# A change to a kernel

A Trainium2 kernel in raw Bass. Each change is traced through the code before it is run; then its result is given, and at the end why.

## The inputs

From the reference program:

~~~python
D_MODEL = 1024
BATCH = 1
SEQ = 256
DEPTH = 1
DEC_BATCH = 8
DEC_SEQ = 1
PAST_LEN = 2048
PAGE_SIZE = 128
A_GROUPS = ((128, 1), (512, 4), (2048, 16))
N_A_GROUPS = len(A_GROUPS)
A_HEADS = 8
A_HEAD_DIM = 64
A_ROT_DIM = A_HEAD_DIM // 4
A_BAND = 128
A_SCALE = A_HEAD_DIM ** -0.5
ROPE_THETA = 500000.0
R_HEADS = 4
R_QK_DIM = D_MODEL // R_HEADS
R_V_DIM = 2 * R_QK_DIM
R_CHUNK = 128
R_THETA = 10000.0
D_FF = ((8 * D_MODEL // 3 + 127) // 128) * 128
EPS = 1e-6
NEG = -1e30
A_QKV_W = N_A_GROUPS * A_HEADS * A_HEAD_DIM
R_QK_W = R_HEADS * R_QK_DIM
R_V_W = R_HEADS * R_V_DIM
SPLIT_SIZES = (A_QKV_W, A_QKV_W, A_QKV_W, R_QK_W, R_QK_W, R_V_W, R_V_W, D_MODEL, D_MODEL)
SPLIT_POINTS = tuple(sum(SPLIT_SIZES[:i + 1]) for i in range(len(SPLIT_SIZES) - 1))
D_IN = sum(SPLIT_SIZES)
kernel_name = 'hybrid_dilated_retention_macaron_step'
_drawn_inputs = setup_inputs
def setup_inputs(seed: int = 0) -> dict:
    key = jax.random.key(seed)
    ks = jax.random.split(key, 19)
    f32 = jnp.float32
    def nrm(k, shape, scale):
        return jax.random.normal(k, shape, f32) * scale
    def gain(k, n):
        return 1.0 + 0.05 * jax.random.normal(k, (DEPTH, n), f32)
    kv_tail = (2, A_HEADS, A_HEAD_DIM)
    return {
        'x_prompt': nrm(ks[0], (BATCH, SEQ, D_MODEL), 1.0),
        'x_sample': nrm(ks[1], (DEC_BATCH, DEC_SEQ, D_MODEL), 1.0),
        'cache_kv_a0': nrm(ks[2], (DEPTH, DEC_BATCH, min(A_GROUPS[0][0], PAST_LEN)) + kv_tail, 1.0),
        'cache_kv_a1': nrm(ks[3], (DEPTH, DEC_BATCH, min(A_GROUPS[1][0], PAST_LEN)) + kv_tail, 1.0),
        'cache_kv_a2': nrm(ks[4], (DEPTH, DEC_BATCH, min(A_GROUPS[2][0], PAST_LEN)) + kv_tail, 1.0),
        'state_ret': nrm(ks[5], (DEPTH, DEC_BATCH, R_HEADS, R_QK_DIM, R_V_DIM), 0.5),
        'ffn1_norm': gain(ks[6], D_MODEL),
        'ffn1_in': nrm(ks[7], (DEPTH, D_MODEL, 2 * D_FF), D_MODEL ** -0.5),
        'ffn1_out': nrm(ks[8], (DEPTH, D_FF, D_MODEL), D_FF ** -0.5),
        'mix_norm': gain(ks[9], D_MODEL),
        'w_in': nrm(ks[10], (DEPTH, D_MODEL, D_IN), D_MODEL ** -0.5),
        'a_q_norm': gain(ks[11], A_HEAD_DIM),
        'a_k_norm': gain(ks[12], A_HEAD_DIM),
        'w_pa': nrm(ks[13], (DEPTH, A_HEADS * A_HEAD_DIM, D_MODEL), (A_HEADS * A_HEAD_DIM) ** -0.5),
        'w_pb': nrm(ks[14], (DEPTH, R_V_W, D_MODEL), R_V_W ** -0.5),
        'w_o': nrm(ks[15], (DEPTH, D_MODEL, D_MODEL), D_MODEL ** -0.5),
        'ffn2_norm': gain(ks[16], D_MODEL),
        'ffn2_in': nrm(ks[17], (DEPTH, D_MODEL, 2 * D_FF), D_MODEL ** -0.5),
        'ffn2_out': nrm(ks[18], (DEPTH, D_FF, D_MODEL), D_FF ** -0.5),
    }
def setup_inputs(seed=0):
    import zlib
    import numpy as np
    out = dict(_drawn_inputs(seed))
    spreads = {}
    factors = {'a_q_norm': 8.0, 'ffn2_norm': 3.014}
    for name, (base, spread) in spreads.items():
        noise = np.random.default_rng([zlib.crc32(name.encode()), seed]).standard_normal(out[name].shape)
        drawn = base * np.exp(spread * noise) if base else spread * noise
        out[name] = jnp.asarray(drawn.astype(out[name].dtype))
    for name, factor in factors.items():
        out[name] = (out[name] * factor).astype(out[name].dtype)
    return out
~~~

## The kernel

This version passes the check below. Parts that the changes do not touch are left out, as marked.

~~~python
from contextlib import ExitStack
import numpy as np
import concourse.bass as bass
from concourse import mybir
F32 = mybir.dt.float32
F32R = mybir.dt.float32r
ALU = mybir.AluOpType
ACT = mybir.ActivationFunctionType
AX = mybir.AxisListType
P = 128
D = 1024
KD = D // P
S = 256
B = 8
# ... lines 15 to 23 left out
RH, RQ, RV = 4, 256, 512
# ... lines 25 to 113 left out
def trunk_step(nc, xT, tables, gains, w16, w11, cache0, cache1, cache2, state_in,
               yT, kT_out, v_out, ret_out, kv0_out, kv1_out, kv2_out, state_out):
    caches, kv_outs = (cache0, cache1, cache2), (kv0_out, kv1_out, kv2_out)
    with ExitStack() as ctx:
# ... lines 118 to 234 left out
        qk_sq_done, qk_ms_psum, qk_rms_done, qk_rinv_done = (
            sem("qk_sq_done"), sem("qk_ms_psum"), sem("qk_rms_done"), sem("qk_rinv_done"))
# ... lines 237 to 242 left out
        os_psum, os_out = sem("os_psum"), sem("os_out")
# ... lines 244 to 272 left out
        def load_half(act, q, j, it=0):
# ... lines 274 to 277 left out
        def hi_half(act, q, j, it=0):
# ... lines 279 to 283 left out
        def lo_half(dve, q, j, it=0):
# ... lines 285 to 288 left out
        def act_ahead(act, q, j, it=0):
# ... lines 290 to 296 left out
        def dve_ahead(dve, q, j, it=0):
# ... lines 298 to 304 left out
        def pe_wait_half(pe, q, j, it=0):
            pe.wait_ge(lo_done, 4 * q + j + 1 + 4 * it)
        def pe_wait_acc(pe, ph, local, keep, it=0):
# ... lines 308 to 315 left out
        def pe_wide_half(pe, ph, qq, j, it=0, wait_x=None, between=None):
# ... lines 317 to 325 left out
        def pe_fo_quad(pe, ph, m, bank, it=0):
# ... lines 327 to 336 left out
        def dve_sum_square(dve, r, m, it=0):
# ... lines 338 to 343 left out
        def act_square(act, r, m, it=0):
# ... lines 345 to 377 left out
        def act_fi_quad(act, ph, qq, it=0):
# ... lines 379 to 388 left out
        def dve_fi_quad(dve, ph, qq, it=0):
# ... lines 390 to 401 left out
        def pool_fi_quad(pool, ph, qq, it=0):
# ... lines 403 to 413 left out
        def act_fo_quad(act, ph, m, it=0, norm=None):
# ... lines 415 to 421 left out
        def dve_add_x(dve, ph, m, factor, bank, it=0):
# ... lines 423 to 425 left out
        def dve_fo_quad(dve, ph, m, it=0, norm=None):
# ... lines 427 to 526 left out
            if h:
                dve.wait_ge(o_psum, h)
            nc.vector.tensor_tensor(a_dec[:, 0:S], bank4[:, 0:S], decay(h, 0, S), ALU.mult).then_inc(adec_done, 1)
            nc.vector.tensor_tensor(a_dec[:, S:S + P], bank4[:, S:S + P], decay(h, 0, P),
                                    ALU.mult).then_inc(adec_done, 1)
        def pe_ret_o(pe, h):
            pe.wait_ge(adec_done, 2 * h + 2)
            if h:
                pe.wait_ge(snew_out, 2 * h)
            for e in range(4):
                out = aux67[:, e // 2, (e % 2) * S:(e % 2 + 1) * S]
                cols = slice(h * RV + e * P, h * RV + (e + 1) * P)
                nc.tensor.matmul(out, v_ret[:, 0, cols], a_dec[:, 0:S], start=True, stop=False)
                last = nc.tensor.matmul(out[:, P:S], v_ret[:, 1, cols], a_dec[:, S:S + P], start=False, stop=True)
            last.then_inc(o_psum, 1)
        def act_ret_o(act, h):
            act.wait_ge(o_psum, h + 1)
            if h:
                act.wait_ge(ob_done, h)
            src = aux67[:].rearrange("p c (e f) -> p (c e) f", e=2)
            nc.scalar.activation(o_ret[:], src, ACT.Copy).then_inc(o_out, 1)
            nc.scalar.activation(o_sq[:], src, ACT.Square).then_inc(osq_done, 1)
        def dve_ret_sum(dve, h):
            dve.wait_ge(osq_done, h + 1)
            if h:
                dve.wait_ge(oms_psum, h)
            nc.vector.tensor_reduce(o_sum[:], o_sq[:].rearrange("p e f -> p f e"), AX.X, ALU.add).then_inc(osum_done, 1)
        def pe_ret_sum(pe, h):
            pe.wait_ge(osum_done, h + 1)
            pe.wait_ge(kdec_done, 2 * h + 2)
            nc.tensor.matmul(bank5[:, 0:S], ones, o_sum[:], start=True, stop=True).then_inc(oms_psum, 1)
        def act_ret_rms(act, h):
            act.wait_ge(oms_psum, h + 1)
            if h:
                act.wait_ge(ob_done, h)
            nc.scalar.activation(o_rms[:], bank5[:, 0:S], ACT.Sqrt, bias=eps, scale=1.0 / RV).then_inc(orms_done, 1)
        def dve_ret_norm(dve, ph, h):
            dve.wait_ge(orms_done, h + 1)
            nc.vector.reciprocal(o_rms[:], o_rms[:]).then_inc(orinv_done, 1)
            dve.wait_ge(orinv_done, h + 1)
            nc.vector.tensor_tensor(o_ret[:], o_ret[:], o_rms[:].unsqueeze(1).to_broadcast([P, 4, S]),
                                    ALU.mult).then_inc(on_done, 1)
            dve.wait_ge(on_done, h + 1)
            dve.wait_ge(out_of["dve"], ph.out0 + 4 * h + 4)
            nc.vector.tensor_tensor(ob[:, 4 * h:4 * h + 4, 0:S], ob[:, 4 * h:4 * h + 4, 0:S], o_ret[:],
                                    ALU.mult).then_inc(ob_done, 1)
        def pe_ret_state(pe, h):
            pe.wait_ge(kdec_done, 2 * h + 2)
            pe.wait_ge(osq_done, h + 1)
            for p in range(2):
                for c in range(2):
                    last = nc.tensor.matmul(aux67[:, p], k_dec[:, c, p * P:(p + 1) * P],
                                            v_ret[:, c, h * RV:(h + 1) * RV], start=c == 0, stop=c == 1)
            last.then_inc(snew_psum, 1)
        def act_ret_state(act, h):
            act.wait_ge(snew_psum, h + 1)
            if h:
                act.wait_ge(ret_stored, 16 * h)
            for p in range(2):
                nc.scalar.activation(s_new[:, p], aux67[:, p], ACT.Copy).then_inc(snew_out, 1)
        def act_gr_tile(act, ph, t):
            act.wait_ge(pe_half, 4 * ph.q0 + t + 1)
            if t >= 2:
                act.wait_ge(out_of["dve"], ph.out0 + t - 1)
            nc.scalar.activation(sig[:, t % 2], acc[t % 4][:, 0:T], ACT.Sigmoid).then_inc(sig_done, 1)
        def dve_gr_tile(dve, ph, t):
            dve.wait_ge(sig_done, t + 1)
            nc.vector.tensor_tensor(ob[:, t], sig[:, t % 2], acc[t % 4][:, 0:T], ALU.mult).then_inc(out_of["dve"], 1)
        def qk_tile(t, it):
            return qk[:, t] if not moving(it) else qk[:, bass.ds(t + 4 * it, 1)].squeeze(1)
        def act_qk_evac(act, ph, qq, j, it=0):
            t = 4 * qq + j
            act.wait_ge(pe_half, 4 * ph.q0 + t + 1 + 4 * it)
            if t >= 2:
                act.wait_ge(qk_ms_psum, t - 1 + 4 * it)
            nc.scalar.activation(qk_sq[:, j % 2], acc[j][:, 0:T], ACT.Square).then_inc(qk_sq_done, 1)
            col = 3 * KD + (0 if t < AT else 1)
            nc.scalar.activation(qk_tile(t, it), acc[j][:, 0:T], ACT.Copy,
                                 scale=gain[:, col:col + 1]).then_inc(out_of["act"], 1)
        def pe_qk_ms(pe, t, it=0):
# ... lines 607 to 614 stand in the diff
                             start=True, stop=True).then_inc(qk_ms_psum, 1)
        def act_qk_rms(act, quad, it=0):
            act.wait_ge(qk_ms_psum, 4 * quad + 4 + 4 * it)
            if quad:
                act.wait_ge(qk_rinv_done, quad + it)
            nc.scalar.activation(qk_rms[:], bank7[:, 128:128 + T], ACT.Sqrt, bias=eps,
                                 scale=1.0 / AE).then_inc(qk_rms_done, 1)
        def dve_qk_rinv(dve, quad, it=0):
            dve.wait_ge(qk_rms_done, quad + 1 + it)
            if quad:
                dve.wait_ge(qk_spread, 4 * quad + 4 * it)
            nc.vector.reciprocal(qk_rinv[:], qk_rms[:]).then_inc(qk_rinv_done, 1)
        def pe_qk_rot(pe, ph, t, it=0):
            pe.wait_ge(out_of["act"], ph.out0 + t + 1 + 4 * it)
            if t:
                pe.wait_ge(qk_sin, t + 4 * it)
            nc.tensor.matmul(bank4[:, 0:T], turn, qk_tile(t, it), start=True, stop=True).then_inc(qk_rot_psum, 1)
        def pool_qk_rot(pool, ph, t):
            pool.wait_ge(out_of["act"], ph.out0 + t + 1)
            nc.gpsimd.tensor_tensor(rot_c[:, t % 2], qk[:, t], const("cos_a"), ALU.mult).then_inc(qk_cos, 1)
            pool.wait_ge(qk_sin, t + 1)
            pool.wait_ge(qk_cos, t + 1)
            nc.gpsimd.tensor_tensor(qk[:, t], rot_c[:, t % 2], rot_s[:, t % 2], ALU.add).then_inc(qk_turned, 1)
        def dve_qk_sin(dve, t, it=0):
            dve.wait_ge(qk_rot_psum, t + 1 + 4 * it)
            if t >= 2:
                dve.wait_ge(qk_turned, t - 1 + 4 * it)
            nc.vector.tensor_tensor(rot_s[:, t % 2], bank4[:, 0:T], const("sin_a"), ALU.mult).then_inc(qk_sin, 1)
        def pe_qk_spread(pe, t, it=0):
            pe.wait_ge(qk_rinv_done, t // 4 + 1 + it)
            if t:
                pe.wait_ge(qk_done, t + 4 * it)
            j = t % 4
            rows = slice(32 * j, 32 * j + 32)
            nc.tensor.matmul(bank5[:, 0:T], const("spread")[rows], qk_rinv[rows], start=True, stop=True).then_inc(qk_spread, 1)
        def dve_qk_norm(dve, t, it=0):
            dve.wait_ge(qk_spread, t + 1 + 4 * it)
            dve.wait_ge(qk_turned, t + 1 + 4 * it)
            nc.vector.tensor_tensor(qk_tile(t, it), qk_tile(t, it), bank5[:, 0:T], ALU.mult).then_inc(qk_done, 1)
        def sp_state_load(sp, b, h, it=0):
            src = state_in[bass.ds(b + it, 1), h].squeeze(0) if moving(it) else state_in[b + it, h]
            src = src.rearrange("(p r) e -> p (r e)", r=2)
            if b:
                sp.wait_ge(state_stored[h], 16 * b + 16 * it)
            sp.dma_start(state[:, h], src).then_inc(state_in_sem[h], 16)
        def sp_state_store(sp, b, h, it=0):
            sp.wait_ge(os_psum, 4 * b + h + 1 + 4 * it)
            dst = state_out[b + it, h] if not moving(it) else state_out[bass.ds(b + it, 1), h].squeeze(0)
            sp.dma_start(dst.rearrange("(p r) e -> p (r e)", r=2), state[:, h]).then_inc(state_stored[h], 16)
        def act_pick(act, b, it=0):
            if b:
                act.wait_ge(vb_psum, RH * b + RH * it)
            nc.scalar.activation(picked[0:PICK], pick[0:PICK, bass.ds(b + it, 1)] if moving(it) else
                                 pick[0:PICK, b:b + 1], ACT.Copy).then_inc(picked_done, 1)
        def pe_state_v(pe, b, h, it=0):
            s = 4 * b + h
            pe.wait_ge(picked_done, b + 1 + it)
            if s:
                pe.wait_ge(state_new, 2 * s + 8 * it)
            nc.tensor.matmul(bank6[:, :], picked[0:PICK, 0:1].to_broadcast([PICK, P]),
                             vr_hl[0:PICK, h * RV:(h + 1) * RV], start=True, stop=True).then_inc(vb_psum, 1)
        def act_state(act, b, h, it=0):
            act.wait_ge(state_in_sem[h], 16 * (b + 1) + 16 * it)
            g0 = TABLES["gamma"][0] + h
            nc.scalar.activation(state[:, h], state[:, h], ACT.Copy, scale=tab[:, g0:g0 + 1]).then_inc(state_scaled, 1)
        def dve_state(dve, b, h, it=0):
            s = 4 * b + h
            dve.wait_ge(state_scaled, s + 1 + 4 * it)
            dve.wait_ge(vb_psum, s + 1 + 4 * it)
            for p in range(2):
                half = state[:, h, p * RV:(p + 1) * RV]
                nc.vector.scalar_tensor_tensor(half, bank6[:, :], kr_s[:, 2 * h + p, bass.ds(b + it, 1)] if moving(it) else kr_s[:, 2 * h + p, b:b + 1], half,
                                               ALU.mult, ALU.add).then_inc(state_new, 1)
        def pe_state_o(pe, b, h, it, e):
            s = 4 * b + h
            if e == 0:
                pe.wait_ge(state_new, 2 * s + 2 + 8 * it)
                if s:
                    pe.wait_ge(os_out, s + 4 * it)
            c = 32 * (h % 2) + B * e
            for p in range(2):
                last = nc.tensor.matmul(bank7[:, c:c + B], state[:, h, p * RV + e * P:p * RV + (e + 1) * P],
                                        qr_s[:, 2 * h + p], start=p == 0, stop=p == 1)
            if e == 3:
                last.then_inc(os_psum, 1)
        def act_state_o(act, b, h, it=0):
            s = 4 * b + h
            act.wait_ge(os_psum, s + 1 + 4 * it)
            own = bank7[:, 32 * (h % 2):32 * (h % 2) + 32].rearrange("p (e b) -> p e b", e=4)
            if moving(it):
                src, dst = (v[:, :, bass.ds(b + it, 1)].squeeze(2) for v in (own, o_s[:, 4 * h:4 * h + 4]))
            else:
                src, dst = own[:, :, b], o_s[:, 4 * h:4 * h + 4, b]
            nc.scalar.activation(dst, src, ACT.Copy).then_inc(os_out, 1)
# ... lines 709 to 916 left out
        fi1, fo1, p_qr, p_kr, p_vr, p_gr, p_qk, p_v, p_gb, p_pb, p_ga, p_pa, p_wo, fi2, fo2 = phases
# ... lines 918 to 921 left out
        ATT_AT = 7
# ... lines 923 to 925 left out
        def _(sp):
# ... lines 927 to 936 left out
            for g in (2, 1, 0):
# ... lines 938 to 940 left out
                for a in range(0, n, ROWS):
                    if a + ROWS < n:
                        pieces.append((dst, src, a, ROWS))
# ... lines 944 to 977 left out
            with sp.Fori(0, p_qk.quads) as it:
# ... lines 979 to 981 left out
            for b in range(p_qk.quads, B):
# ... lines 983 to 997 left out
                    sp.wait_ge(pe_half, 4 * q + 2)
                    roll_more(sp, 1)
            paced = 4 * fi2.q0
            while done < len(pieces):
                sp.wait_ge(pe_half, paced)
                roll_more(sp, 1)
                paced += 3
            sp.wait_ge(rolled, 16 * len(pieces))
            sp.wait_ge(qks_out, 6)
            sp.wait_ge(vs_out, AT)
            for g in range(G):
                w = caches[g].shape[1]
                sp.dma_start(kv_outs[g][:, w - 1, 0:AW], k_s[0:B, g * AW:(g + 1) * AW]).then_inc(stored, 16)
                sp.dma_start(kv_outs[g][:, w - 1, AW:2 * AW], v_s[0:B, g * AW:(g + 1) * AW]).then_inc(stored, 16)
            for m in range(KD):
                sp.wait_ge(out_of["dve"], fo2.out0 + m + 1)
                sp.dma_start(yT[:, m], x[:, m]).then_inc(stored, 16)
            sp.wait_ge(stored, 16 * STORES)
            sp.wait_ge(ret_stored, 16 * RH)
        @block.scalar
        def _(act):
            for j in range(4):
                load_half(act, 0, j)
            for m in range(KD):
                if m % (KD // 2) == 0:
                    act.wait_ge(x_in[2 * m // KD], 16)
                act_square(act, 0, m)
            act.wait_ge(const_in, 32)
            for j in range(2):
                hi_half(act, 0, j)
            act_norm(act, 0)
            for j in range(2, 4):
                hi_half(act, 0, j)
            for j in range(3):
                act.wait_ge(lo_done, j + 1)
                load_half(act, 1, j)
            def ffn(fi, fo, norm):
                act_fi_quad(act, fi, 0)
                with act.Fori(0, fi.quads - 3) as it:
                    act_fi_quad(act, fi, 1, it)
                for qq in range(fi.quads - 2, fi.quads):
                    act_fi_quad(act, fi, qq)
                with act.Fori(0, fo.quads // 2 - 1) as it:
                    for m in range(2):
                        act_fo_quad(act, fo, m, 2 * it, norm)
                for m in range(fo.quads - 2, fo.quads):
                    act_fo_quad(act, fo, m, 0, norm)
            ffn(fi1, fo1, 1)
            for which, ph in enumerate((p_qr, p_kr)):
                for qq in range(ph.quads):
                    act_rr_quad(act, ph, qq, which)
            for t in range(16):
                act_ahead(act, p_vr.q0 + t // 4, t % 4)
                act_v_tile(act, p_vr, t)
                if t:
                    act_v_small(act, p_vr, t - 1)
            act_v_small(act, p_vr, 15)
            act.wait_ge(tab_in, 16)
            act.wait_ge(rr_done, 2 * RH)
            act.wait_ge(rr_pool, 6 * RH)
            nc.scalar.activation(qr_s[:], qr[:, :, S:T], ACT.Copy).then_inc(rs_copied, 1)
            nc.scalar.activation(kr_s[:], kr[:, :, S:T], ACT.Copy).then_inc(rs_copied, 1)
            act.wait_ge(cleared, 2)
            act.wait_ge(vrs_out, 16)
            nc.scalar.activation(vr_hl[0:B], vs_ret[0:B], ACT.Copy).then_inc(vr_hi, 1)
            nc.scalar.activation(pick[0:PICK], const("pick", PICK), ACT.Copy).then_inc(pick_done, 1)
            act.wait_ge(pick_done, 1)
            act_pick(act, 0)
            for h in range(RH):
                for j in range(4):
                    if j == 0:
                        act_ret_k(act, h)
                    if j == 1:
                        act_ret_o(act, h)
                    if j == 2:
                        act_ret_state(act, h)
                    if j == 3:
                        act_ret_rms(act, h)
                    act_gr_tile(act, p_gr, 4 * h + j)
                    act_ahead(act, p_gr.q0 + h, j)
# ... lines 1078 to 1090 stand in the diff
            with act.Fori(0, AT // 4 - 1) as it:
                qk_quad(1, it)
            with act.Fori(0, AT // 4) as it:
                qk_quad(AT // 4, it)
# ... lines 1095 to 1108 stand in the diff
                    act_v_small(act, p_v, i)
                if t == 9:
                    act.wait_ge(os_out, B * RH)
                    nc.scalar.activation(o_s2[:], o_s[:], ACT.Square).then_inc(small_act, 1)
                if t == 10:
                    act.wait_ge(small_pe, 1)
                    nc.scalar.activation(os_sum[:].rearrange("p h b -> p (h b)"), bank4[:, 0:RH * B], ACT.Sqrt,
                                         bias=eps, scale=1.0 / RV).then_inc(small_act, 1)
                for n in QS_TURNED.get(t, ()):
                    act_samples_rows(act, n)
            def split_ob(h):
                nc.scalar.activation(obh[:, 4 * h:4 * h + 4], ob[:, 4 * h:4 * h + 4], ACT.Copy).then_inc(ob_hi, 1)
            act.wait_ge(small_step, 4)
            for h in range(RH):
                act.wait_ge(state_stored[h], 16 * B)
            split_ob(0)
            for t in range(KD):
                if t == 0:
                    act_v_small(act, p_v, AT - 1)
                for i in range(3 * t, 3 * t + 3):
                    if i % 2:
                        act_dec_q(act, i)
                act_ahead(act, p_gb.q0 + t // 4, t % 4)
                if t < 3:
                    split_ob(t + 1)
                act.wait_ge(pe_half, 4 * p_gb.q0 + t + 1)
                act.wait_ge(ob_split, 1 + t // 4)
                nc.scalar.activation(gate_b[:, t], acc[t % 4][:, 0:T], ACT.Sigmoid).then_inc(out_of["act"], 1)
            def att(i):
                if i >= 1:
                    turned_copy(act, i - 1, 0)
                if i < 16:
                    act_exp(act, i)
                    act_prob(act, i)
                if i >= 1:
                    act_pv(act, i - 1)
            def split_oa(n):
                act.wait_ge(att_out, 4 * n + 4)
                nc.scalar.activation(oah[:, n], oa[:, n], ACT.Copy).then_inc(oa_hi, 1)
            for i in range(16):
                if i == 0:
                    act_dec_exp(act)
                if i >= ATT_AT:
                    att(i - ATT_AT)
                act_ahead(act, p_pb.q0 + i // 4, i % 4)
                if i == 1:
                    act_dec_turn(act)
            act.wait_ge(dec_dve, DEC_DVE)
            for t in range(KD):
                att(16 - ATT_AT + t)
                act_ahead(act, p_ga.q0 + t // 4, t % 4)
                act.wait_ge(pe_half, 4 * p_ga.q0 + t + 1)
                nc.scalar.activation(gate_a[:, t], acc[t % 4][:, 0:T], ACT.Sigmoid).then_inc(out_of["act"], 1)
                for n in OA_SPLIT.get(t, ()):
                    split_oa(n)
            for j in range(4):
                for m in (2 * j, 2 * j + 1):
                    act.wait_ge(merge_done, m + 1)
                    nc.scalar.activation(hh[:, m], merge[:, m % 2], ACT.Copy).then_inc(merge_hi, 1)
                act_ahead(act, p_pa.q0, j)
            for m in range(KD):
                act.wait_ge(out_of["dve"], p_wo.out0 + m + 1)
                act_square(act, 2, m)
                if m < 3:
                    act_samples_rows(act, 3 + m)
                if m == KD - 1:
                    act_norm(act, 2)
                act_ahead(act, p_wo.q0 + m // 4, m % 4)
            ffn(fi2, fo2, None)
        @block.vector
        def _(dve):
            for m in range(KD):
                dve_sum_square(dve, 0, m)
            dve.wait_ge(const_in, 32)
            for n in range(2):
                dve.wait_ge(x_in[n], 16)
            lo_half(dve, 0, 0)
            lo_half(dve, 0, 1)
            dve_norm(dve, 0)
            lo_half(dve, 0, 2)
# ... lines 1189 to 1229 left out
            def qk_quad(qq, it=0):
                for j in range(4):
# ... lines 1232 to 1240 left out
                    dve_ahead(dve, p_qk.q0 + qq, j, it)
# ... lines 1242 to 1245 left out
            with dve.Fori(0, p_qk.quads - 2) as it:
                qk_quad(2, it)
            for t in range(AT):
                s = RH * p_qk.quads + t
# ... lines 1250 to 1255 left out
                if t == 1:
                    dve_qk_rinv(dve, p_qk.quads - 1)
# ... lines 1258 to 1326 left out
            for m in range(KD):
                dve.wait_ge(pe_half, 4 * p_wo.q0 + m + 1)
                dve_add_x(dve, p_wo, m, 1.0, m % 4)
                dve_sum_square(dve, 2, m)
                if m == KD - 1:
                    dve_norm(dve, 2)
                dve_ahead(dve, p_wo.q0 + m // 4, m % 4)
            ffn(fi2, fo2, None)
        @block.gpsimd
        def _(pool):
            def ffn(fi):
                with pool.Fori(0, fi.quads) as it:
                    pool_fi_quad(pool, fi, 0, it)
            pool_norm(pool, 0)
            nc.gpsimd.memset(vr_hl[0:PICK].bitcast(F32), 0.0).then_inc(cleared, 1)
            nc.gpsimd.memset(q_hl[0:PICK].bitcast(F32), 0.0).then_inc(cleared, 1)
            ffn(fi1)
            pool_norm(pool, 1)
            pool.wait_ge(tab_in, 16)
            for which, ph in enumerate((p_qr, p_kr)):
                for h in range(RH):
                    turn_head(pool, nc.gpsimd, ph, h, which)
            for t in range(2 * AT):
                pool_qk_rot(pool, p_qk, t)
            def split_ob(h):
                pool.wait_ge(ob_hi, h + 1)
                nc.gpsimd.tensor_tensor(obl[:, 4 * h:4 * h + 4], ob[:, 4 * h:4 * h + 4],
                                        obh[:, 4 * h:4 * h + 4].bitcast(F32), ALU.subtract).then_inc(ob_split, 1)
            for h, items in enumerate(((1,), (3, 5), (7,), range(9, B * G, 2))):
                split_ob(h)
                for i in items:
                    dec_mul(pool, nc.gpsimd, i)
            for m in range(KD):
                pool.wait_ge(merge_hi, m + 1)
                nc.gpsimd.tensor_tensor(hl[:, m], merge[:, m % 2], hh[:, m].bitcast(F32),
                                        ALU.subtract).then_inc(merge_split, 1)
            pool_norm(pool, 2)
            ffn(fi2)
        @block.tensor
        def _(pe):
            def ffn(fi, fo, r):
                pe_enter(pe, fi)
                norm = normed_tile(pe, r)
                pe_wide_first(fi, norm)
                with pe.Fori(0, fi.quads - 1) as it:
                    for j in range(4):
                        pe_wide_half(pe, fi, 1, j, it)
                with pe.Fori(0, fo.quads // 2) as it:
                    for m in range(2):
                        pe_fo_quad(pe, fo, m, m, 2 * it)
            def pe_wide_first(ph, norm):
                for j in range(4):
                    pe_wide_half(pe, ph, 0, j, 0, norm if j == 0 else None)
            pe.wait_ge(const_in, 32)
            pe_norm(pe, 0)
            ffn(fi1, fo1, 0)
            pe_norm(pe, 1)
            for ph in (p_qr, p_kr):
                pe_enter(pe, ph)
                for qq in range(ph.quads):
                    for j in range(4):
                        pe_wide_half(pe, ph, qq, j, 0, normed_tile(pe, 1) if ph is p_qr and qq == 0 and j == 0 else None)
            pe.wait_ge(tab_in, 16)
            for t in range(16):
                pe_wide_half(pe, p_vr, t // 4, t % 4, between={7: [lambda: pe_v_tile(pe, p_vr, t - 1)]} if t else None)
            pe_enter(pe, p_gr)
            pe.wait_ge(rr_done, 2 * RH)
            pe.wait_ge(rr_pool, 6 * RH)
            def ret_a(h):
                if h == 0:
                    pe.wait_ge(vr_out, 16)
                    pe.wait_ge(vrs_out, 16)
                pe_ret_a(pe, h)
            for h in range(RH):
                pe_wide_half(pe, p_gr, h, 0, between={2: [lambda: pe_v_tile(pe, p_vr, 15)] if h == 0 else [],
                                                      6: [lambda: ret_a(h)]})
                pe_wide_half(pe, p_gr, h, 1, between={4: [lambda: pe_ret_o(pe, h)]})
                pe_wide_half(pe, p_gr, h, 2, between={5: [lambda: pe_ret_state(pe, h)]})
                pe_wide_half(pe, p_gr, h, 3, between={4: [lambda: pe_ret_sum(pe, h)]})
            pe_enter(pe, p_qk)
# ... lines 1407 to 1425 stand in the diff
                pe.wait_ge(adec_done, 2 * RH)
                pe.wait_ge(snew_out, 2 * RH)
                pe.wait_ge(vr_lo, 1)
            def qk_quad(qq, it=0):
                for j in range(4):
                    steps = slot_steps(4 * qq + j, it)
                    if 4 * qq + j == 1:
                        steps[0].insert(0, bank_waits)
                    pe_wide_half(pe, p_qk, qq, j, it, between=steps)
            qk_quad(0)
            qk_quad(1)
            with pe.Fori(0, p_qk.quads - 2) as it:
                qk_quad(2, it)
            pe_enter(pe, p_v)
            def v_tile(i):
                if i == 0:
                    pe.wait_ge(qk_sin, 2 * AT)
                    pe.wait_ge(qk_done, 2 * AT)
                if i == AT - 2:
                    pe.wait_ge(small_act, 2)
                pe_v_tile(pe, p_v, i)
            def small_sum():
                pe.wait_ge(small_step, 1)
                pe.wait_ge(v_out_sem, AT - 3)
                pe.wait_ge(vs_out, AT - 3)
                nc.tensor.matmul(bank4[:, 0:RH * B], ones, os_sum[:].rearrange("p h b -> p (h b)"), start=True,
                                 stop=True).then_inc(small_pe, 1)
            def q_rows(n):
                if n == 0:
                    pe.wait_ge(os_out, B * RH)
                pe_samples_rows(pe, n)
            for t in range(AT):
                steps = slot_steps(RH * p_qk.quads + t)
                for k, i in zip((6, 7), V_TURNED.get(t, ())):
                    steps[k].append(lambda i=i: v_tile(i))
                for k, n in zip((3, 5), QS_TURNED.get(t, ())):
                    steps[k].append(lambda n=n: q_rows(n))
                if t == 10:
                    steps[7].append(small_sum)
                pe_wide_half(pe, p_v, t // 4, t % 4, between=steps)
            def first_key():
                pe_v_tile(pe, p_v, AT - 1)
                pe.wait_ge(qks_out, 3)
                pe.wait_ge(qs_lo, 3)
                pe_dec_q(pe, 0)
            for t in range(KD):
                steps = {k: [lambda i=3 * t + n: pe_dec_q(pe, i)] for n, k in enumerate((2, 4, 7))}
                if t == 0:
                    steps[2] = [first_key]
                pe_wide_half(pe, p_gb, t // 4, t % 4, between=steps)
            pe_enter(pe, p_pb)
            pe.wait_ge(ob_split, RH)
            def att_steps(i):
                steps = {k: [] for k in range(KD)}
                if i < 16:
                    steps[0].append(lambda: pe_scores(pe, i))
                if i == 1:
                    steps[3].append(lambda: pe.wait_ge(dec_dve, DEC_DVE))
                if i >= 1:
                    steps[3].append(lambda: pe_turn(pe, i - 1))
                    steps[7].append(lambda: pe_pv(pe, i - 1))
                return steps
            for i in range(16):
                m = i // 2
                pe_wait_half(pe, p_pb.q0 + i // 4, i % 4)
                if i % 2 == 0:
                    pe_wait_acc(pe, p_pb, m, 4)
                steps = att_steps(i - ATT_AT) if i >= ATT_AT else {k: [] for k in range(KD)}
                if i == 0:
                    steps[5].append(lambda: pe_dec_scores(pe))
                if i == 1:
                    steps[7].append(lambda: pe_dec_turn(pe))
                if i == 2:
                    steps[3].append(lambda: pe_dec_own(pe))
                for n, v in enumerate(DEC_V.get(i, ())):
                    steps[4 + n if i == 2 else (1, 3, 4, 6, 7)[n]].append(lambda v=v: pe_dec_v(pe, v))
                for t in range(8):
                    for step in steps[t]:
                        step()
                    k = 8 * (i % 2) + t
# ... lines 1506 to 1557 left out
def kernel(**inputs):
# ... lines 1559 to 1582 left out
    for g, (window, _) in enumerate(GROUPS):
        keep = min(window, S)
        prompt.append(np.stack([k[S - keep:, g], v[S - keep:, g]], axis=1)[None, None])
    sample = [r[f"kv{g}_out"].reshape(i[f"cache_kv_a{g}"].shape) for g in range(G)]
    return (y[None, :S], y[S:, None], *prompt, r["ret_out"][None, None], *sample, r["state_out"][None])
~~~

## The check

Each version is built for the chip and then run in the instruction-level simulator with its race detector on. The run must end, and the outputs must be finite and agree with the reference within bounds. A version can fail by a data race, a semaphore race, a deadlock, NaN or inf, wrong values, a read of memory that it has not written, or a refusal by the build. The simulator fills memory that was never written with NaN and refuses most reads of bytes that still belong to an earlier tile. The race detector takes semaphore waits and drains, with what follows from them, as order. Queue order serves between TensorE's matmuls and transposes, except in the row-tile case below; on another engine it does not order a compute instruction's write after an earlier compute instruction's read, whatever the distance. It also counts as data races, when nothing orders them, two engines on one PSUM bank and 32-partition quadrant, reads included; two matmuls from different row tiles of one tiling mode into one bank and quadrant; and two Pool instructions in which different Q7 cores both read or both write the same 16 partitions, the cores being counted from each operand's start partition. A wait on an engine's compute instruction covers its earlier compute instructions. Most reads of SBUF or PSUM bytes last written under another tensor's name are refused, padding included.

## Change 1, to the kernel above

~~~diff
--- before.py
+++ after.py
@@ -607,8 +607,8 @@
             pe.wait_ge(qk_sq_done, t + 1 + 4 * it)
             if t >= 4 and t % 4 == 0:
                 pe.wait_ge(qk_rms_done, t // 4 + it)
-            if t:
-                pe.wait_ge(os_out, t + 4 * it)
+            if t < B * RH:
+                pe.wait_ge(os_out, t + 1 + 4 * it)
             j = t % 4
             nc.tensor.matmul(bank7[32 * j:32 * j + 32, 128:128 + T],
                              blocks[:, 0:P:4], qk_sq[:, t % 2],
@@ -1078,13 +1078,13 @@
             def qk_quad(qq, it=0):
                 for j in range(4):
                     t = 4 * qq + j
+                    if t >= 2:
+                        act_state_o(act, (t - 2) // 4, (t - 2) % 4, it)
                     if j == 1 and qq:
                         act_qk_rms(act, qq - 1, it)
                     act_ahead(act, p_qk.q0 + qq, j, it)
                     act_qk_evac(act, p_qk, qq, j, it)
                     act_state(act, qq, j, it)
-                    if t >= 2:
-                        act_state_o(act, (t - 2) // 4, (t - 2) % 4, it)
                     if j == 0 and qq:
                         act_pick(act, qq, it)
             qk_quad(0)
@@ -1095,14 +1095,14 @@
             act.wait_ge(ret_stored, 16 * RH)
             for t in range(AT):
                 s = RH * p_qk.quads + t
+                if s - 2 < B * RH:
+                    act_state_o(act, (s - 2) // 4, (s - 2) % 4)
                 if t == 1:
                     act_qk_rms(act, p_qk.quads - 1)
                 act_ahead(act, p_v.q0 + t // 4, t % 4)
                 act_v_tile(act, p_v, t)
                 if s < B * RH:
                     act_state(act, s // 4, s % 4)
-                if s - 2 < B * RH:
-                    act_state_o(act, (s - 2) // 4, (s - 2) % 4)
                 if s % 4 == 0 and s < B * RH:
                     act_pick(act, s // 4)
                 for i in V_TURNED.get(t, ()):
@@ -1407,19 +1407,20 @@
             def slot_steps(t, it=0):
                 steps = {k: [] for k in range(KD)}
                 last_q = 2 * AT
+                if t >= 2 and t - 2 < B * RH:
+                    if t % 4 == 2 and t >= 6 and t - 3 < last_q:
+                        steps[0].append(lambda: pe.wait_ge(qk_rms_done, t // 4 + it))
+                    for e in range(4):
+                        steps[0].append(lambda e=e: pe_state_o(pe, (t - 2) // 4, (t - 2) % 4, it, e))
                 if t >= 1 and t - 1 < B * RH:
                     steps[0].append(lambda: pe_state_v(pe, (t - 1) // 4, (t - 1) % 4, it))
                 if t >= 2 and t - 2 < last_q:
-                    steps[1].append(lambda: pe_qk_ms(pe, t - 2, it))
-                    steps[2].append(lambda: pe_qk_rot(pe, p_qk, t - 2, it))
+                    steps[0].append(lambda: pe_qk_rot(pe, p_qk, t - 2, it))
                 spreads = QK_LAST.get(t - last_q, ()) if t >= last_q else (t - 6,) if t >= 6 else ()
-                for k, i in zip((3, 6), spreads):
+                for k, i in zip((0, 6), spreads):
                     steps[k].append(lambda i=i: pe_qk_spread(pe, i, it))
-                if t >= 2 and t - 2 < B * RH:
-                    if t % 4 == 1 and t - 2 < last_q:
-                        steps[4].append(lambda: pe.wait_ge(qk_rms_done, t // 4 + it))
-                    for k, e in ((4, 0), (5, 1), (6, 2), (7, 3)):
-                        steps[k].append(lambda e=e: pe_state_o(pe, (t - 2) // 4, (t - 2) % 4, it, e))
+                if t >= 2 and t - 2 < last_q:
+                    steps[0].append(lambda: pe_qk_ms(pe, t - 2, it))
                 return steps
             def bank_waits():
                 pe.wait_ge(orms_done, RH)
~~~

### Trace

**Step 1. Hunks.**
- `pe_qk_ms`: the guard `if t: os_out >= t + 4*it` becomes `if t < B * RH: os_out >= t + 1 + 4*it`. It touches bank7 columns from 128 and `os_out`.
- ACT `qk_quad`: `act_state_o(t-2)` moves to the head of the slot. It touches bank7 reads, `os_psum`, `os_out`.
- ACT V loop: the same move, with `s-2`.
- PE `slot_steps`: nearly everything goes into step 0, in the order rms wait, state_o(t-2), state_v(t-1), rot(t-2), spread, ms(t-2). The rms wait moves from `t % 4 == 1` to `t % 4 == 2`. The first spread goes from step 3 to step 0, and a second one stays at 6. Banks 4, 5, 6 and 7 are touched.

**Step 2. Bank7, ACT reads of samples against PE writes.** PE writes bank7 by state_o (all quadrants, columns 0 to 63) and by ms (quadrant j). ACT reads it in `act_state_o` and `act_qk_rms`. Same bank and quadrant means that every pair needs an order, whatever the columns.

Slot 2: PE state_o(0) waits `state_new >= 2` and increments `os_psum` to 1. ACT waits `os_psum >= 1`, reads, and makes `os_out` 1. PE ms(0) waits `os_out >= 0+1`. Slot 3: state_o(1) waits `if s: os_out >= 1`; ms(1) waits 2. Slot 10+4it in the loop: state_o(8) waits 8+4it, ms(8) waits 9+4it. Slot 25: state_o(23) waits 23, ms(23) waits 24. From slot 26 only state_o remains, waiting s. Each PE write follows the previous sample read. `t < B*RH` is 23 < 32, always true. This pair is ordered.

**Step 3. Bank7, the rms read.** The rms read of quad k is in ACT slot 4k+5, after `act_state_o` of sample 4k+3, and waits `qk_ms_psum >= 4k+4`, which ms(4k+3) gives in PE slot 4k+5. Is the next PE write to bank7 held? It is state_o(4k+4) in slot 4k+6, and the new line waits `qk_rms_done >= t // 4 + it`. At t=6 that is 1; at t=10 in the loop, 2+it; at t=26, 6, admitted by `t - 3 < last_q` (23 < 24). The last rms, quad 5, is in ACT V slot 1, which is s=25. Slot 2 has no earlier rms, so `t >= 6` loses nothing. The removed wait at `t % 4 == 1` is not missed: state_o(4k+3) now precedes ms(4k+3), hence precedes the rms read, by `qk_ms_psum`.

**Step 4. Deadlock through the new `os_out` wait.** PE half t now needs ACT's state_o(t-2) of ACT slot t. Does ACT reach it before half t ends? Its predecessors are slot t-1: evac(t-1) needs `pe_half` of t-1; `act_state(t-1)` needs the state load; pick(b) at 4b needs `vb_psum >= 4b`, i.e. state_v(4b-1) in PE slot 4b. None needs half t. The old ms(t-2) already needed state_o(t-3), which stood behind `act_state(t-1)`, so the load dependency is not new. The move ahead of `act_ahead` and of evac(t), which waits for half t, is what keeps this acyclic. At slot 25, ms(23) needs ACT V slot 0 to finish: `act_v_tile` of tile 0, act_state(24), pick(6) with `vb_psum >= 24`, and any `V_TURNED[0]` entry. That table is left out.

**Step 5. Deadlock through ms placed after rot and spread.** ms(t-2) now stands behind rot (needs sin(t-3)) and spread(t-6) (needs norm(t-7)). Could DVE reach those only after something that ms(t-2) feeds? The candidate is slot 4k+5, where ms(4k+3) feeds rms k and then rinv k. But `dve_qk_rinv` itself waits `qk_spread >= 4*quad`, that is spread(4k-1), a wait also in the passing code. On PE that spread follows the old rot(4k+3), needing sin(4k+2), and needs norm(4k-2). The passing version ends, so DVE must already issue both before rinv k. For k=1, slot 9: spread(3) needs norm(2), rot(7) needs sin(6), both ahead of rinv(1). For k=0, slot 5, there is no spread; rot(3) needs sin(2). There the DVE position is in lines left out, but its loop body carries the same order as later quads.

**Step 6. Spreads and rinv at the tail.** The regular spread(4k) is in slot 4k+6, a slot after ms(4k+3), so the rinv it needs has no cycle. In the tail, `QK_LAST` decides. Spread(20) needs rinv 5, fed by ms(23) in slot 25. A `QK_LAST[1]` whose first entry were 20 would put spread(20) before ms(23) in step 0 and block. With 19 first, a 20 at step 6 still comes after ms(23). `QK_LAST` is left out, so this stays an open risk. The regular cadence (18 in slot 24, 19 in slot 25) would be safe.

**Step 7. Banks 4, 5, 6.** rot into bank4 waits `qk_sin >= t`, spread into bank5 waits `qk_done >= t`, state_v into bank6 waits `state_new >= 2*s`. These travel with their functions. Consecutive spreads use different row tiles into bank5, but the DVE norm stands between them by `qk_done`. At slot 1 `bank_waits` is inserted at index 0, ahead of state_v(0), so the retention readers of banks 4 to 7 are still waited for before the first write; state_o begins in slot 2.

**Step 8. Order of state_o and state_v.** state_o(t-2) waits `state_new >= 2(t-2)+2`, and state_v(t-1) waits 2(t-1), the same number. Neither needs the other, since vb for sample t-2 was written in slot t-1. `picked_done` for b at slot 4b+1 comes from ACT slot 4b.

**Step 9. Accumulation.** The Trainium skill's PSUM page says that `first_mm` clears bits over the bank in written quadrants and leaves the data. Each state_o group of two matmuls is issued back to back, and ms is a single matmul with start and stop, so no open group in bank7 loses its bits. The wide products accumulate in `acc` tiles, elsewhere.

**Step 10. Other buffers.** `qk_sq[:, t%2]` is rewritten by evac(t) after `qk_ms_psum >= t-1`, which is ms(t-2), unchanged. `qk_rms` is rewritten after `qk_rinv_done`. The store from `state[:, h]` still waits `os_psum`, merely earlier. In the V loop, the square of `o_s` at t=9 (s=33) waits `os_out >= 32`, and state_o(31) is issued at the head of that slot. PE `q_rows` waits the same count and is served.

**Step 11. Weighing.** The riskiest access is PE's state_o(4k+4) write into bank7 beside the ACT rms read; `steps[0].append(lambda: pe.wait_ge(qk_rms_done, t // 4 + it))` closes it, and `os_out >= t + 1` closes ms against the sample read. No fault is visible. What remains is a hang through the unseen `QK_LAST` or `V_TURNED` tables. The forecast is a pass.

Verdict before the run: it passes the check (chance of passing: 84 in 100).

### Result

The version passed the check.

## Why change 1 passed

A near version deadlocked:

~~~text
DeadlockException: Deadlock detected!
simulate(): machine quiescent with 42 timeline(s) still parked — deadlock:
  core 0 I-1445: parked on SemWait { wait: SyncWait { sync_type: semaphore, id: 110, ant_name: Some("pe_half"), wait_mode: sem_ge_imm, wait_value: Some(127), wait_reg: None }, receive_overhead_ns: 8 }
  core 0 I-3443: parked on SemWait { wait: SyncWait { sync_type: semaphore, id: 108, ant_name: Some("hi_done"), wait_mode: sem_ge_imm, wait_value: Some(131), wait_reg: None }, receive_overhead_ns: 7 }
[cut]
~~~

From that version to this one:

~~~diff
--- before.py
+++ after.py
@@ -1079,4 +1079,6 @@
                 for j in range(4):
                     t = 4 * qq + j
+                    if t >= 2:
+                        act_state_o(act, (t - 2) // 4, (t - 2) % 4, it)
                     if j == 1 and qq:
                         act_qk_rms(act, qq - 1, it)
@@ -1084,6 +1086,4 @@
                     act_qk_evac(act, p_qk, qq, j, it)
                     act_state(act, qq, j, it)
-                    if t >= 2:
-                        act_state_o(act, (t - 2) // 4, (t - 2) % 4, it)
                     if j == 0 and qq:
                         act_pick(act, qq, it)
@@ -1096,4 +1096,6 @@
             for t in range(AT):
                 s = RH * p_qk.quads + t
+                if s - 2 < B * RH:
+                    act_state_o(act, (s - 2) // 4, (s - 2) % 4)
                 if t == 1:
                     act_qk_rms(act, p_qk.quads - 1)
@@ -1102,6 +1104,4 @@
                 if s < B * RH:
                     act_state(act, s // 4, s % 4)
-                if s - 2 < B * RH:
-                    act_state_o(act, (s - 2) // 4, (s - 2) % 4)
                 if s % 4 == 0 and s < B * RH:
                     act_pick(act, s // 4)
~~~

The place most easily broken is the new PE wait `pe.wait_ge(os_out, t + 1 + 4 * it)` in `pe_qk_ms`. The product for tile t-2, in step 0 of half t, now needs sample t-2 copied out, not sample t-3. ACT makes that copy in its own slot t, whose evacuation waits for `pe_half` of half t. So the copy must be issued before that evacuation, and `if t >= 2: act_state_o(act, (t - 2) // 4, (t - 2) % 4, it)` at the head of `qk_quad` does so.

The near version kept that call behind `act_qk_evac` and `act_state`. PE stops inside half 2 on `os_out >= 1`, ACT stops in slot 2 on the half's end, and the cycle is closed. The parked wait `pe_half` at 127 is likely ACT's in slot 2: 4 * q0 + 3 gives 127 for q0 = 31. The wait for `hi_done` at 131 is likely DVE's, fed by ACT. The rule comes from the code: each queue's in-order waits form a cycle.

Bank7 stays ordered too. Each ms follows the sample copy, and the next quad's first `pe_state_o` follows the rms read through `qk_rms_done, t // 4 + it`. The simulator's race detector agrees; no chip run is shown.

The trace in hindsight. The forecast was right. Step 4 decided it: the move ahead of evac(t) "is what keeps this acyclic", which the near version's deadlock bears out. Steps 2 and 3 closed the bank7 conflicts with the right counts.

One detail of step 8 is false, without effect on the verdict: for b = 0, `picked_done` comes from `act_pick(act, 0)` before the `p_qk` slots, not from ACT slot 0. The other steps hold. The pass settles the open doubts of step 6 (`QK_LAST`) and step 4 (`V_TURNED`): neither table makes a cycle in this run. Steps 4 and 6 rested on those left-out tables. Step 5 rested on left-out DVE lines and inferred their order from the passing version; the bodies of `act_ahead` and `dve_ahead` were not printed either.

To carry over. When a wait on another engine's copy is tightened by one, check that the copying engine issues that copy before any wait on the end of the half in which the tightened wait stands, in the first slot, the loop and the tail.
